# Splitting the expert value-row accumulation between the tensor and vector engines in the groups that overlap the next batch's projection-to-output work

A Trainium2 kernel in raw Bass, reviewed for correctness before it was run.

## The reference

~~~python
import math
import jax, jax.numpy as jnp
from jax import lax
import numpy as np
D_MODEL = 1024
BATCH = 1
SEQ = 1024
DEPTH = 1
D_MIX = D_MODEL
SB_HEADS = 8
HEAD_DIM = 64
SB_WIDTH = SB_HEADS * HEAD_DIM
CONV_GROUPS = 8
CONV_WIDTH = D_MIX - SB_WIDTH
CONV_K = 3
SB_BLOCK = 128
N_KEYS = 128
N_EXPERTS = N_KEYS * N_KEYS
PEER_HEADS = 8
PEER_DK = 256
D_HALF = PEER_DK // 2
PEER_TOPK = 16
PEER_CHUNK = 128
EPS = 1e-6
kernel_name = "hymba_sb_conv_peer_block"
def rmsnorm(x, g):
    xf = x.astype(jnp.float32)
    y = xf * lax.rsqrt(jnp.mean(xf * xf, axis=-1, keepdims=True) + EPS)
    return (y * g.astype(jnp.float32)).astype(x.dtype)
def stick_breaking_attention(q, k, v):
    S = q.shape[2]
    scale = 1.0 / math.sqrt(q.shape[-1])
    outs = []
    for i in range(S // SB_BLOCK):
        t0 = i * SB_BLOCK
        L = t0 + SB_BLOCK
        qb = q[:, :, t0:L].astype(jnp.float32)
        kb = k[:, :, :L].astype(jnp.float32)
        vb = v[:, :, :L].astype(jnp.float32)
        z = jnp.einsum('bhqd,bhkd->bhqk', qb, kb) * scale
        t_pos = t0 + jnp.arange(SB_BLOCK)[:, None]
        s_pos = jnp.arange(L)[None, :]
        mask = s_pos < t_pos
        log_1m = jnp.where(mask, jax.nn.log_sigmoid(-z), 0.0)
        suffix = lax.cumsum(log_1m, axis=3, reverse=True) - log_1m
        a = jnp.where(mask, jnp.exp(jax.nn.log_sigmoid(z) + suffix), 0.0)
        outs.append(jnp.einsum('bhqk,bhkd->bhqd', a, vb))
    return jnp.concatenate(outs, axis=2).astype(q.dtype)
def short_gated_conv(gb, gc, hc, conv_w, conv_b):
    S = hc.shape[1]
    u = gc * hc
    up = jnp.pad(u, ((0, 0), (CONV_K - 1, 0), (0, 0)))
    y = sum(conv_w[j] * up[:, j:j + S] for j in range(CONV_K)) + conv_b
    return gb * y
def peer(xn, wq, keys, u_tab, v_tab):
    B, S, D = xn.shape
    xt = xn.reshape(-1, PEER_CHUNK, D)
    def chunk(xc):
        q = (xc @ wq).reshape(PEER_CHUNK, PEER_HEADS, PEER_DK).astype(jnp.float32)
        s1 = jnp.einsum('thd,hnd->thn', q[..., :D_HALF], keys[0].astype(jnp.float32))
        s2 = jnp.einsum('thd,hnd->thn', q[..., D_HALF:], keys[1].astype(jnp.float32))
        v1, i1 = lax.top_k(s1, PEER_TOPK)
        v2, i2 = lax.top_k(s2, PEER_TOPK)
        cand = (v1[..., :, None] + v2[..., None, :]).reshape(PEER_CHUNK, PEER_HEADS, PEER_TOPK * PEER_TOPK)
        cand_idx = (i1[..., :, None] * N_KEYS + i2[..., None, :]).reshape(PEER_CHUNK, PEER_HEADS, PEER_TOPK * PEER_TOPK)
        best, pos = lax.top_k(cand, PEER_TOPK)
        idx = jnp.take_along_axis(cand_idx, pos, axis=-1)
        g = jax.nn.softmax(best, axis=-1)
        u = u_tab[idx]
        act = jax.nn.gelu(jnp.einsum('td,thkd->thk', xc, u))
        w = g.astype(xc.dtype) * act
        return jnp.einsum('thk,thkd->td', w, v_tab[idx])
    return lax.map(chunk, xt).reshape(B, S, D)
def setup_inputs(seed: int = 0) -> dict:
    key = jax.random.key(seed)
    ks = jax.random.split(key, 14)
    f32 = jnp.float32
    nrm = lambda k, shape, s: jax.random.normal(k, shape, f32) * s
    gain = lambda k, shape: 1.0 + 0.02 * jax.random.normal(k, shape, f32)
    return {
        "x": jax.random.normal(ks[0], (BATCH, SEQ, D_MODEL), f32),
        "mix_norm_g": gain(ks[1], (DEPTH, D_MODEL)),
        "w_in": nrm(ks[2], (DEPTH, D_MODEL, 3 * SB_WIDTH + 3 * CONV_WIDTH), D_MODEL ** -0.5),
        "conv_w": nrm(ks[3], (DEPTH, CONV_K, CONV_WIDTH), 0.5),
        "conv_b": nrm(ks[4], (DEPTH, CONV_WIDTH), 0.02),
        "attn_out_g": gain(ks[5], (DEPTH, SB_WIDTH)),
        "conv_out_g": gain(ks[6], (DEPTH, CONV_WIDTH)),
        "w_out": nrm(ks[7], (DEPTH, D_MIX, D_MODEL), D_MIX ** -0.5),
        "ffn_norm_g": gain(ks[8], (DEPTH, D_MODEL)),
        "peer_wq": nrm(ks[9], (DEPTH, D_MODEL, PEER_HEADS * PEER_DK), D_MODEL ** -0.5),
        "peer_keys": nrm(ks[10], (DEPTH, 2, PEER_HEADS, N_KEYS, D_HALF), D_HALF ** -0.5),
        "peer_u": nrm(ks[11], (DEPTH, N_EXPERTS, D_MODEL), D_MODEL ** -0.5),
        "peer_v": nrm(ks[12], (DEPTH, N_EXPERTS, D_MODEL), 0.5),
        "final_norm_g": gain(ks[13], (D_MODEL,)),
    }
def reference(x, mix_norm_g, w_in, conv_w, conv_b, attn_out_g, conv_out_g, w_out,
              ffn_norm_g, peer_wq, peer_keys, peer_u, peer_v, final_norm_g):
    B, S, D = x.shape
    for layer in range(DEPTH):
        h = rmsnorm(x, mix_norm_g[layer])
        proj = h @ w_in[layer]
        q, k, v, gb, gc, hc = jnp.split(proj, 6, axis=-1)
        heads = lambda t: t.reshape(B, S, SB_HEADS, HEAD_DIM).transpose(0, 2, 1, 3)
        o_attn = stick_breaking_attention(heads(q), heads(k), heads(v))
        o_attn = o_attn.transpose(0, 2, 1, 3).reshape(B, S, SB_WIDTH)
        o_conv = short_gated_conv(gb, gc, hc, conv_w[layer], conv_b[layer])
        mixed = jnp.concatenate([rmsnorm(o_attn, attn_out_g[layer]),
                                 rmsnorm(o_conv, conv_out_g[layer])], axis=-1)
        x = x + mixed @ w_out[layer]
        xn = rmsnorm(x, ffn_norm_g[layer])
        x = x + peer(xn, peer_wq[layer], peer_keys[layer], peer_u[layer], peer_v[layer])
    return rmsnorm(x, final_norm_g)
_drawn_inputs = setup_inputs
def setup_inputs(seed=0):
    import zlib
    import numpy as np
    out = dict(_drawn_inputs(seed))
    spreads = {}
    factors = {}
    for name, (base, spread) in spreads.items():
        noise = np.random.default_rng([zlib.crc32(name.encode()), seed]).standard_normal(out[name].shape)
        drawn = base * np.exp(spread * noise) if base else spread * noise
        out[name] = __import__('jax').numpy.asarray(drawn.astype(out[name].dtype))
    for name, factor in factors.items():
        out[name] = (out[name] * factor).astype(out[name].dtype)
    return out
~~~

## The kernel before

This version passed the check below.

Parts that the change does not touch are left out, as marked.

~~~python
from contextlib import ExitStack
import concourse.bass as bass
from concourse import mybir
F32 = mybir.dt.float32
BF16 = mybir.dt.bfloat16
U32 = mybir.dt.uint32
ALU = mybir.AluOpType
ACT = mybir.ActivationFunctionType
AX_X = mybir.AxisListType.X
P = 128
EPS = 1e-6
GELU_CUBE = 0.044715
GELU_TANH = 0.7978845608028654
LN_SET, TANH_SET = "natural_log_exp_and_others", "exp_and_others"
LOWEST = -3.0e38
MASKED = -1.0e30
D = 1024
KD = D // P
S = 1024
CHUNKS = S // P
BATCHES = [[0], [1, 2], [3, 4, 5], [6, 7]]
TMAX = max(len(b) for b in BATCHES) * P
HEADS, DH = 8, 64
W = HEADS * DH
JW = W // P
PH, TOPK, NKEYS = 8, 16, 128
LISTS = 2 * PH
SLOTS = PH * TOPK
GROUP = 4
GROUPS = SLOTS // GROUP
EARLY_PARTS = 1
PARTS = 3
RING = 2 * GROUP
PE_COLS = 512
BANKS = 6
WSLOTS = 8
KEYS_STAY = 2
KEEP = 4
def proj_tiles():
    return [(kind, j) for j in range(JW) for kind in ("k", "q", "v", "hc", "gc", "gb")]
def att_blocks(c):
    return [(c, half, b) for half in range(2) for b in range(c, -1, -1)]
def heads_per_search(bi):
    return 2 if bi == 0 else 4
def search(at, k, c, h):
    at(k, "dve", "pair_sums", c, h)
    at(k, "dve", "top_pairs", c, h, 0)
    if heads_per_search(batch_of(c)) == 4:
        at(k + 1, "dve", "top_pairs", c, h, 2)
    at(k + 2, "dve", "gate_start", c, h)
    at(k + 2, "act", "gate_exp", c, h)
    at(k + 2, "dve", "look_up", c, h)
    at(k + 3, "dve", "experts", c, h)
def front_steps(bi):
# ... lines 55 to 66 left out
    for i, (kind, j) in enumerate(proj_tiles()):
        at(k, "pe", "proj", bi, i)
        if kind == "gc":
            at(k + 2, "dve", "gate_h", bi, j)
            at(k + 3, "act", "conv_tap2", bi, j)
        elif kind == "gb":
            at(k + 3, "dve", "conv_taps", bi, j)
        else:
            at(k + 2, "act", "store_proj", bi, i)
        k += 1
# ... lines 77 to 80 left out
    for c in chunks:
# ... lines 82 to 97 left out
        at(d + 1, "act", "root_mix", c)
        at(d + 2, "pe", "out_proj", c, 0)
        at(d + 3, "dve", "add_mix", c, 0)
        at(d + 3, "pe", "out_proj", c, 1)
        at(d + 4, "dve", "add_mix", c, 1)
        at(d + 5, "act", "square_x2", c)
# ... lines 104 to 130 left out
COST = {"gate_h": 0.9, "conv_taps": 1.6, "att_soft": 0.8, "att_carry": 0.6, "gain_mix": 1.2, "add_mix": 1.3,
# ... lines 132 to 135 left out
LONG_STEP = 2.0
BY_TOKENS = ("proj", "query", "key_scores", "top_keys", "gate_h", "conv_taps")
def timeline():
# ... lines 139 to 141 left out
    def weight(bi, step):
        time = {"dve": 0.0, "pe": 0.0, "act": 0.0, "sp": 0.0}
        for eng, name, *_ in step:
            scale = len(BATCHES[bi]) * P / TMAX if name in BY_TOKENS else 1.0
            time[eng] += COST.get(name, 0.3) * scale
        return 0.15 + max(time["dve"] / 2.3, time["pe"] / 2.9, time["act"] / 3.5)
# ... lines 148 to 150 left out
    for step in front_steps(0):
        out += phases(step)
        if known:
            for _ in range(EARLY_PARTS):
                if chunk0[early][0] < known:
                    out.append(("group", 0, *chunk0[early]))
                    early += 1
        for eng, name, *args in step:
            if name == "experts":
                if not known:
                    out.append(("front", "sp", "load_chunk", 0))
                known = (args[1] + heads_per_search(0)) * TOPK // GROUP
    steps = {bi: front_steps(bi) for bi in range(1, len(BATCHES))}
    total = {bi: sum(weight(bi, s) for s in st) for bi, st in steps.items()}
# ... lines 165 to 167 left out
    for c in range(CHUNKS):
        busy = next((bi for bi, (a, b) in span.items() if a <= c < b), None)
        if busy is None:
            out.append(("body", c, 0, 1))
            if c > 0:
                out += [("front", "sp", "load_final_gain", c - 1), ("front", "act", "final_root", c - 1),
                        ("front", "dve", "final_scale", c - 1), ("front", "sp", "store_y", c - 1)]
            if c + 1 < CHUNKS:
                out.append(("front", "sp", "load_chunk", c + 1))
            out.append(("body", c, 1, GROUPS // 2 - 2))
            out.append(("body", c, GROUPS // 2 - 1, 1))
        else:
            a, b = span[busy]
            for g in range(GROUPS):
                for part in range(PARTS):
                    done = ((c - a) * GROUPS + g) * PARTS + part + 1 - (early if c == 0 else 0)
                    if done <= 0:
                        continue
                    out.append(("group", c, g, part))
                    goal = total[busy] * (done + 0.01) / ((b - a) * GROUPS * PARTS - (early if c == 0 else 0))
                    while nxt[busy] < len(steps[busy]) and spent[busy] < goal:
                        if part == 1 and dve_time(steps[busy][nxt[busy]]) > LONG_STEP:
                            break
                        spent[busy] += weight(busy, steps[busy][nxt[busy]])
                        out += phases(steps[busy][nxt[busy]])
                        nxt[busy] += 1
                if g == (8 if c + 1 < b else GROUPS - 4):
                    out.append(("front", "sp", "load_chunk", c + 1))
                if g == 0 and c > 0:
                    out += [("front", "sp", "load_final_gain", c - 1), ("front", "act", "final_root", c - 1)]
                if g == 1 and c > 0:
                    out += [("front", "dve", "final_scale", c - 1), ("front", "sp", "store_y", c - 1)]
            if c + 1 == b:
                while nxt[busy] < len(steps[busy]):
                    out += phases(steps[busy][nxt[busy]])
                    nxt[busy] += 1
        out.append(("front", "dve", "final_sum", c))
    c = CHUNKS - 1
    out += [("front", "sp", "load_final_gain", c), ("front", "act", "final_root", c),
            ("front", "dve", "final_scale", c), ("front", "sp", "store_y", c)]
    return out
def wide_groups(line):
    start = {}
    for b in range(1, len(BATCHES)):
        c = BATCHES[b][0] - 1
        found = line.index(("front", "dve", "pair_sums", BATCHES[b][0], 0))
        start[c] = min(g for g in range(GROUPS) if ("group", c, g, 0) in line[found:])
    return start
def batch_of(c):
    return next(i for i, b in enumerate(BATCHES) if c in b)
def bank_uses(name, args):
    if name in ("turn_h", "turn_xn"):
        return [(name, args[0], i) for i in range(2)]
    if name in ("proj", "query", "key_scores"):
        return [(name, *args)]
    if name == "att_z":
        return [("att", args[0])]
    if name == "sum_mix":
        return [("sum", args[0])]
    if name == "out_proj":
        return [("out", *args, part) for part in range(2)]
    return []
def bank_frees(name, args):
    if name == "store_h":
        return [("turn_h", args[0], i) for i in range(2)]
    if name == "store_xn":
        return [("turn_xn", args[0], i) for i in range(2)]
    if name == "store_proj":
        return [("proj", *args)]
    if name == "gate_h":
        return [("proj", args[0], proj_tiles().index(("gc", args[1])))]
    if name == "conv_taps":
        return [("proj", args[0], proj_tiles().index(("gb", args[1])))]
    if name == "att_exp":
        return [("att", args[0])]
    if name == "root_mix":
        return [("sum", args[0])]
    if name == "add_mix":
        return [("out", *args, part) for part in range(2)]
    if name == "store_query":
        return [("query", *args)]
    if name == "top_keys":
        return [("key_scores", *args)]
    return []
def build(nc, x, w_in, w_out, wq, keys, uv, cols_in, g_ffn, g_fin, out):
    line = timeline()
    wide_from = wide_groups(line)
    phases = [ph[1:] for ph in line if ph[0] == "front"]
    use_no, bank_no, before, freed_by, free_count = {}, {}, {}, {}, {"act": 0, "dve": 0}
    turns, holder = {"all": 0, "att": 0, "mix": 0}, {}
    for eng, name, *args in phases:
        for u in bank_uses(name, args):
            use_no[u] = len(use_no)
            pool_of = "att" if u[0] == "att" else "mix" if u[0] in ("sum", "out", "turn_xn") else "all"
            choice = {"all": range(BANKS), "att": range(2, BANKS), "mix": range(2)}[pool_of]
            bank_no[u] = choice[turns[pool_of] % len(choice)]
            turns[pool_of] += 1
            before[u] = holder.get(bank_no[u])
            holder[bank_no[u]] = u
        for u in bank_frees(name, args):
            free_count[eng] += 1
            freed_by[u] = (eng, free_count[eng])
    per_batch = len(proj_tiles()) + KD + LISTS
    n_tiles = per_batch * len(BATCHES)
    loads = [(name, *args) for _, name, *args in phases if name in ("load_x", "load_x_again")]
    x_loads = {what: i + 1 for i, what in enumerate(loads)}
    searches = [(args[0], args[1]) for _, name, *args in phases if name == "experts"]
    search_no = {what: i + 1 for i, what in enumerate(searches)}
    def found(c, h):
        hs = heads_per_search(batch_of(c))
        return search_no[(c, h // hs * hs)]
# ... lines 279 to 284 left out
    with ExitStack() as ctx:
        def sb(name, shape, dt=F32):
            return ctx.enter_context(nc.sbuf_tensor(name, shape, dt))
        def sem(name):
            return ctx.enter_context(nc.semaphore(name))
        ring = sb("ring", [P, RING, 2 * D])
        wpool = sb("wpool", [P, WSLOTS, KD * P])
        kT = sb("kT", [P, JW, S])
# ... lines 293 to 297 left out
        xn = sb("xn", [P, 2, D])
        acc = sb("acc", [P, 2, D])
        lt = sb("lt", [P, 2, 512])
        lb = sb("lb", [P, 2, 512])
# ... lines 302 to 306 left out
        cur_idx = sb("cur_idx", [P, RING], U32)
        diag = sb("diag", [P, 2, GROUP, P])
        ident = sb("ident", [P, P])
        neg_tri = sb("neg_tri", [P, P])
# ... lines 311 to 347 left out
        NPAIR = TOPK * TOPK
# ... lines 349 to 356 left out
        def big(c):
            if c == 0:
                return xn[:, 1, :], acc[:, 1, :]
            return hflat[:, 0:4 * NPAIR], hflat[:, 4 * NPAIR:8 * NPAIR]
        vacc = ctx.enter_context(nc.psum_tensor("vacc", [P, PE_COLS], F32))
        banks = [ctx.enter_context(nc.psum_tensor(f"bank{i}", [P, 512], F32)) for i in range(BANKS)]
        o_ps = ctx.enter_context(nc.psum_tensor("o_ps", [P, 512], F32))
        bank = lambda u: banks[bank_no[u]]
        x2_d = nc.dram_tensor("x2_scratch", (CHUNKS, P, D), F32).ap()
        xn_d = nc.dram_tensor("xn_scratch", (CHUNKS, P, D), F32).ap()
# ... lines 367 to 408 left out
        s_gw = sem("s_gw")
        s_vd = sem("s_vd")
        s_diag = sem("s_diag")
        s_vp = sem("s_vp")
        s_fsum = sem("s_fsum")
        s_fsq = sem("s_fsq")
        s_fg = sem("s_fg")
        s_y = sem("s_y")
        s_out = sem("s_out")
        block = ctx.enter_context(nc.Block())
        N_SMALL = 8
        BODIES = GROUPS // 2
        def lc_of(c):
            return BATCHES[batch_of(c)].index(c)
        def span(c):
            return slice(lc_of(c) * P, (lc_of(c) + 1) * P)
        def is_wide(c, i, q):
            return c in wide_from and 2 * i + q >= wide_from[c]
        def gather_line(eng_group, eng_front, me):
            for kind, *rest in line:
                if kind == "front":
                    if rest[0] == me:
                        eng_front(rest[1], rest[2:])
                elif eng_group is None:
                    continue
                elif kind == "group":
                    c, g, part = rest
                    eng_group(c, g // 2, g % 2, part, g == 0, g == GROUPS - 1)
                else:
                    c, first, count = rest
                    if count == 1:
                        for q in range(2):
                            for part in range(PARTS):
                                eng_group(c, first, q, part, first == 0 and q == 0, first == BODIES - 1 and q == 1)
                    else:
                        yield c, first, count
        @block.sync
        def _(sp):
            sp.dma_start(cols[:, :], cols_in).then_inc(s_const, 16)
            state = {"x": 0, "w": 0}
            def last_use(n):
                bi, i = divmod(n, per_batch)
                if i < len(proj_tiles()):
                    return ("proj", bi, i)
                if i < len(proj_tiles()) + KD:
                    return ("out", BATCHES[bi][-1], 1, 1)
                return ("query", bi, i - len(proj_tiles()) - KD)
            def load_w():
# ... lines 457 to 464 left out
                elif i < len(proj_tiles()) + KD:
                    k = i - len(proj_tiles())
                    src = w_out[0, k * P:(k + 1) * P, :]
                else:
                    t = i - len(proj_tiles()) - KD
                    src = wq[t]
                sp.dma_start(wpool[:, n % WSLOTS, :], src).then_inc(s_w[n % WSLOTS], 16)
            def front(name, args):
                if name == "load_x":
                    c, = args
                    first_of_batch = c == BATCHES[batch_of(c)][0]
                    if c > 0:
                        sp.wait_ge(s_hn, c)
                    if first_of_batch and c > 0:
                        sp.wait_ge(s_full, use_no[("key_scores", batch_of(c) - 1, LISTS - 1)] + 1)
                    sp.dma_start(xb[:, 0, :], x[0, c * P:(c + 1) * P, :]).then_inc(s_x, 16)
                elif name == "load_x_again":
                    c, = args
                    if c > BATCHES[batch_of(c)][0]:
                        sp.wait_ge(s_spx, 32 * c)
                    else:
                        sp.wait_ge(s_hn, BATCHES[batch_of(c)][-1] + 1)
                    sp.dma_start(xb[:, 0, :], x[0, c * P:(c + 1) * P, :]).then_inc(s_x, 16)
# ... lines 488 to 498 left out
                elif name == "load_chunk":
# ... lines 500 to 503 left out
                    if c == 1:
                        sp.wait_ge(s_exp, found(0, PH - 1))
                    sp.wait_ge(s_spx, 32 * (c + 1))
                    sp.dma_start(xn[:, c % 2, :], xn_d[c]).then_inc(s_chunk[c % 2], 16)
                    sp.dma_start(acc[:, c % 2, :], x2_d[c]).then_inc(s_chunk[c % 2], 16)
                elif name == "load_final_gain":
                    c, = args
                    sp.wait_ge(s_fsq, c + 1)
                    sp.dma_start(xn[:, c % 2, :], bcast_rows(g_fin)).then_inc(s_fg, 16)
                elif name == "store_y":
                    c, = args
                    sp.wait_ge(s_y, c + 1)
                    sp.dma_start(out[0, c * P:(c + 1) * P, :], acc[:, c % 2, :]).then_inc(s_out, 16)
            def bcast_rows(g):
                return g.rearrange("o d -> (o d)").partition_broadcast(P)
# ... lines 519 to 541 left out
        def _(pool):
# ... lines 543 to 557 left out
            nc.gpsimd.affine_select(out=bias_m[:, :], in_=bias_m[:, :], compare_op=ALU.is_gt, fill=MASKED, base=0,
                                    pattern=[[1, P]], channel_multiplier=-1).then_inc(s_pool, 1)
            def group(c, i, q, part, first, last):
                if part:
                    return
                n = i + c * BODIES
                h = (2 * i + q) * GROUP // TOPK if isinstance(i, int) else PH - 1
                pool.wait_ge(s_exp, found(c, h))
                used = (n * 2 + q - 2) * GROUP
                very_first = c == 0 and isinstance(i, int) and i == 0
                if not very_first:
                    pool.wait_ge(s_vd, used + 1)
                sl = slice(q * GROUP, (q + 1) * GROUP)
                nc.gpsimd.tensor_copy(cur_idx[:, sl], idx[:, c % KEEP, bass.ds(i * RING + q * GROUP, GROUP)])\
                    .then_inc(s_idx, 1)
                pool.wait_ge(s_idx, n * 2 + q + 1)
                pool.sem_inc(s_go, 1)
                for s in range(q * GROUP, (q + 1) * GROUP):
                    if not very_first:
                        pool.wait_ge(s_vd, used + s % GROUP + 1)
                        pool.wait_ge(s_vp, used + s % GROUP + 1)
                        pool.sem_inc(s_go, 1)
                    nc.gpsimd.indirect_dma_start(ring[:, s, :], None, uv,
                                                 bass.IndirectOffsetOnAxis(ap=cur_idx[:, s:s + 1], axis=0))\
                        .then_inc(s_gat[s], 16)
            for c, first, count in gather_line(group, None, "pool"):
                with pool.Fori(first, first + count) as i:
                    for q in range(2):
                        for part in range(PARTS):
                            group(c, i, q, part, False, False)
        @block.scalar
        def _(act):
# ... lines 590 to 596 left out
                chain["ss"] += 1
                ins.then_inc(s_ss, 1)
                act.wait_ge(s_ss, chain["ss"])
            def inv_root(dst, src, n, done):
                ss(nc.scalar.activation(dst, src, ACT.Ln, bias=eps[:, 0:1], scale=1.0 / n))
                nc.scalar.activation(dst, dst, ACT.Exp, scale=-0.5).then_inc(done, 1)
            def group(c, i, q, part, first, last):
                if part == 0:
                    return
                n = i + c * BODIES
                sl = slice(q * GROUP, (q + 1) * GROUP)
                if part == 1:
                    use_tables(TANH_SET)
                    act.wait_ge(s_gcu, n * 2 + q + 1)
                    nc.scalar.activation(g_th[:, sl], g_cu[:, sl], ACT.Tanh, scale=GELU_TANH * GELU_CUBE)\
                        .then_inc(s_gth, 1)
                    return
                act.wait_ge(s_gw, n * 2 + q + 1)
                for s in range(GROUP):
                    ins = nc.scalar.activation(diag[:, q, s, :], ident[:, :], ACT.Copy,
                                               scale=g_w[:, q * GROUP + s:q * GROUP + s + 1])
                ins.then_inc(s_diag, 1)
            def front(name, args):
                if name in ("norm_x", "att_log", "root_mix", "square_x2", "final_root"):
                    use_tables(LN_SET)
                if name == "norm_x":
                    c, = args
                    bi = batch_of(c)
                    if c == 0:
                        act.wait_ge(s_pool, 8)
                        act.wait_ge(s_const, 16)
                    act.wait_ge(s_x, 16 * x_loads[("load_x", c)])
                    if c - 1 in BATCHES[bi]:
                        act.wait_ge(s_full, use_no[("turn_h", c - 1, 1)] + 1)
                    ss(nc.scalar.activation(xb[:, 1, :], xb[:, 0, :], ACT.Square, accum_out=st[:, 0:1]))
                    ss(nc.scalar.activation(st[:, 1:2], st[:, 0:1], ACT.Ln, bias=eps[:, 0:1], scale=1.0 / D))
                    ss(nc.scalar.activation(st[:, 2:3], st[:, 1:2], ACT.Exp, scale=-0.5))
                    nc.scalar.activation(xb[:, 1, :], xb[:, 0, :], ACT.Copy, scale=st[:, 2:3]).then_inc(s_hn, 1)
                elif name == "store_h":
                    c, = args
                    if c > 0:
                        act.wait_ge(s_exp, found(BATCHES[batch_of(c)][0] - 1, PH - 1))
                    for k in range(KD):
                        u = ("turn_h", c, k // 4)
# ... lines 641 to 646 left out
                elif name == "store_proj":
# ... lines 648 to 650 left out
                    T = len(chunks) * P
                    u = ("proj", bi, t)
                    act.wait_ge(s_full, use_no[u] + 1)
                    src = bank(u)[:, 0:T]
# ... lines 655 to 658 left out
                    elif kind == "v":
                        ins = nc.scalar.activation(vN[:, chunks[0]:chunks[0] + len(chunks), j * P:(j + 1) * P],
                                                   src.rearrange("p (c n) -> p c n", n=P), ACT.Copy)
                    else:
                        if bi + j > 0:
                            act.wait_ge(s_u, bi * JW + j)
                        ins = nc.scalar.activation(hcs[:, 0:T], src, ACT.Copy)
                    ins.then_inc(s_act_free, 1)
                elif name == "conv_tap2":
                    bi, j = args
                    T = len(BATCHES[bi]) * P
# ... lines 670 to 694 left out
                elif name == "square_mix":
                    c, = args
                    act.wait_ge(s_o, att_no[(c, 1, 0)] + 1)
                    act.wait_ge(s_dve_free, freed_by[("proj", batch_of(c), len(proj_tiles()) - 1)][1])
                    if c > BATCHES[batch_of(c)][0]:
                        act.wait_ge(s_full, use_no[("turn_xn", c - 1, 1)] + 1)
# ... lines 701 to 727 left out
                elif name == "store_query":
                    bi, t = args
                    T = len(BATCHES[bi]) * P
# ... lines 731 to 740 left out
                elif name == "final_root":
                    c, = args
                    act.wait_ge(s_fsum, c + 1)
                    ss(nc.scalar.activation(xn[:, c % 2, :], acc[:, c % 2, :], ACT.Square, accum_out=st[:, 11:12]))
                    ss(nc.scalar.activation(st[:, 12:13], st[:, 11:12], ACT.Ln, bias=eps[:, 0:1], scale=1.0 / D))
                    nc.scalar.activation(st[:, 13:14], st[:, 12:13], ACT.Exp, scale=-0.5).then_inc(s_fsq, 1)
            use_tables(LN_SET)
            for c, first, count in gather_line(group, front, "act"):
                use_tables(TANH_SET)
                with act.Fori(first, first + count) as i:
                    for q in range(2):
                        for part in range(PARTS):
                            group(c, i, q, part, False, False)
        @block.tensor
        def _(pe):
# ... lines 756 to 758 left out
                return bank(u)
            def w_tile(n):
                pe.wait_ge(s_w[n % WSLOTS], 16 * (n // WSLOTS + 1))
                return wpool[:, n % WSLOTS, :]
            def freed(u):
                eng, count = freed_by[u]
                pe.wait_ge(s_act_free if eng == "act" else s_dve_free, count)
            def group(c, i, q, part, first, last):
                if part != 2:
                    return
                n = i + c * BODIES
                if first and c > 0:
                    pe.wait_ge(s_fsum, c)
                wide = is_wide(c, i, q)
                first_wide = wide and 2 * i + q == wide_from[c]
                if first_wide:
                    pe.wait_ge(s_gain, BATCHES[batch_of(c) + 1][-1] + 1)
                pe.wait_ge(s_diag, n * 2 + q + 1)
                for s in range(GROUP):
                    ins = nc.tensor.matmul(vacc[:, :], diag[:, q, s, :], ring[:, q * GROUP + s, D:D + PE_COLS],
                                           start=first and s == 0, stop=last and s == GROUP - 1,
                                           skip_group_check=True)
                    if wide:
                        ins = nc.tensor.matmul(o_ps[:, :], diag[:, q, s, :], ring[:, q * GROUP + s, D + PE_COLS:2 * D],
                                               start=first_wide and s == 0, stop=last and s == GROUP - 1,
                                               skip_group_check=True)
                    ins.then_inc(s_vp, 1)
            def front(name, args):
                if name in ("turn_h", "turn_xn"):
                    c, = args
                    if name == "turn_h":
                        pe.wait_ge(s_hn, c + 1)
                    else:
                        pe.wait_ge(s_xn2, c + 1)
                    for i in range(2):
                        b = take((name, c, i))
                        for k in range(4):
                            ins = nc.tensor.transpose(b[:, k * P:(k + 1) * P],
                                                      xb[:, 1, (4 * i + k) * P:(4 * i + k + 1) * P], ident[:, :])
                        ins.then_inc(s_full, 1)
                elif name == "proj":
                    bi, t = args
                    kind, j = proj_tiles()[t]
                    chunks = BATCHES[bi]
                    T = len(chunks) * P
                    if t == 0:
                        freed(("turn_h", chunks[-1], 1))
                    b = take(("proj", bi, t))
                    w = w_tile(wt_proj(bi, t))
                    if kind == "v":
                        for lc in range(len(chunks)):
                            for k in range(KD):
                                ins = nc.tensor.matmul(b[:, lc * P:(lc + 1) * P], hT[:, k, lc * P:(lc + 1) * P],
                                                       w[:, k * P:(k + 1) * P], start=k == 0, stop=k == KD - 1)
                    else:
                        for k in range(KD):
                            ins = nc.tensor.matmul(b[:, 0:T], w[:, k * P:(k + 1) * P], hT[:, k, 0:T],
                                                   start=k == 0, stop=k == KD - 1)
                    ins.then_inc(s_full, 1)
                elif name == "att_z":
                    m, = args
                    c, half, kb = m
                    if half == 0 and kb == c:
                        freed(("proj", batch_of(c), proj_tiles().index(("v", JW - 1))))
                    b = take(("att", m))
                    rows = slice(half * DH, (half + 1) * DH)
# ... lines 825 to 829 left out
                elif name == "att_suffix":
# ... lines 831 to 835 left out
                    if kb == c:
                        for i in range(4):
                            nc.tensor.matmul(b[:, i * P:(i + 1) * P], ident[:, :], bias_m[:, :], start=False,
                                             stop=False, skip_group_check=True)
                    else:
                        pe.wait_ge(s_carry, carry_no[(c, half, kb + 1)])
                        nc.tensor.matmul(b[:, :], neg_one[:, :].broadcast_to([P, P]), rs[:, 0:512], start=False, stop=False,
# ... lines 843 to 845 left out
                elif name == "att_out":
                    m, = args
                    c, half, kb = m
                    freed(("att", m))
                    if c > 0 and kb == c and half == 0:
                        pe.wait_ge(s_sq, c)
                        pe.wait_ge(s_gain, c)
# ... lines 853 to 863 left out
                elif name == "sum_mix":
# ... lines 865 to 872 left out
                    ins.then_inc(s_full, 1)
                elif name == "out_proj":
                    c, n = args
                    pe.wait_ge(s_gain, c + 1)
# ... lines 877 to 884 left out
                elif name == "query":
                    bi, t = args
                    T = len(BATCHES[bi]) * P
# ... lines 888 to 895 left out
                elif name == "key_scores":
                    bi, t = args
                    if t == 0 and bi < KEYS_STAY:
                        pe.wait_ge(s_keyload, 16)
                    elif t == 0:
                        pe.wait_ge(s_keysin, 16 * (bi - KEYS_STAY + 1))
                    keysT = key_dst if bi < KEYS_STAY else xbflat.rearrange("p (t n) -> p t n", t=LISTS)
                    freed(("query", bi, t))
                    b = take(("key_scores", bi, t))
# ... lines 905 to 908 left out
            pe.wait_ge(s_pool, 8)
            for c, first, count in gather_line(group, front, "pe"):
                with pe.Fori(first, first + count) as i:
                    for q in range(2):
                        for part in range(PARTS):
                            group(c, i, q, part, False, False)
        @block.vector
        def _(dve):
            n_tk = [0]
            n_mx = [0]
            def count(ins):
                n_tk[0] += 1
                ins.then_inc(s_tk, 1)
            def passed():
                dve.wait_ge(s_tk, n_tk[0])
            def tkc(ins):
                count(ins)
                passed()
            def group(c, i, q, part, first, last):
                n = i + c * BODIES
                G = n * 2 + q
                sl = slice(q * GROUP, (q + 1) * GROUP)
                if part == 2:
                    weights(G, sl)
                    if is_wide(c, i, q):
                        dve.sem_inc(s_vd, GROUP)
                    else:
                        add_rows(c, G, q, first)
                    return
                if first and part == 0:
                    dve.wait_ge(s_chunk[c % 2], 32 * (c // 2 + 1))
                half = q * GROUP + part * GROUP // 2
                for s in range(half, half + GROUP // 2):
                    dve.wait_ge(s_gat[s], (n + 1) * 16)
                    ins = nc.vector.tensor_tensor_reduce(out=ring[:, s, 0:D], in0=ring[:, s, 0:D],
                                                         in1=xn[:, c % 2, :], scale=1.0, scalar=0.0, op0=ALU.mult,
                                                         op1=ALU.add, accum_out=dots[:, s:s + 1])
                if part == 0:
                    return
                ins.then_inc(s_dot, 1)
                dve.wait_ge(s_dot, G + 1)
                xx = dots[:, sl]
                nc.vector.tensor_tensor(g_sq[:, sl], xx, xx, ALU.mult).then_inc(s_gsq, 1)
                nc.vector.tensor_tensor(g_xg[:, sl], xx, gate[:, c % KEEP, bass.ds(i * RING + q * GROUP, GROUP)],
                                        ALU.mult).then_inc(s_gxg, 1)
                dve.wait_ge(s_gsq, G + 1)
                nc.vector.scalar_tensor_tensor(out=g_cu[:, sl], in0=g_sq[:, sl], scalar=1.0 / GELU_CUBE, in1=xx,
                                               op0=ALU.add, op1=ALU.mult).then_inc(s_gcu, 1)
            def weights(G, sl):
                dve.wait_ge(s_gth, G + 1)
                dve.wait_ge(s_gxg, G + 1)
                nc.vector.scalar_tensor_tensor(out=g_w[:, sl], in0=g_th[:, sl], scalar=1.0, in1=g_xg[:, sl],
                                               op0=ALU.add, op1=ALU.mult).then_inc(s_gw, 1)
            def add_rows(c, G, q, first):
                dve.wait_ge(s_gw, G + 1)
                for k in range(GROUP):
                    if not (first and c == 0 and k == 0):
                        dve.wait_ge(s_vd, G * GROUP + k)
                    s = q * GROUP + k
                    nc.vector.scalar_tensor_tensor(out=acc[:, c % 2, PE_COLS:D], in0=ring[:, s, D + PE_COLS:2 * D],
                                                   scalar=g_w[:, s:s + 1], in1=acc[:, c % 2, PE_COLS:D],
                                                   op0=ALU.mult, op1=ALU.add).then_inc(s_vd, 1)
            def front(name, args):
                if name == "gate_h":
                    bi, j = args
                    T = len(BATCHES[bi]) * P
                    u = ("proj", bi, proj_tiles().index(("gc", j)))
                    hc = ("proj", bi, proj_tiles().index(("hc", j)))
                    dve.wait_ge(s_full, use_no[u] + 1)
                    dve.wait_ge(s_act_free, freed_by[hc][1])
                    if bi + j > 0:
                        dve.wait_ge(s_cv, 2 * (bi * JW + j))
                        before = (bi, j - 1) if j else (bi - 1, JW - 1)
                        gb = ("proj", before[0], proj_tiles().index(("gb", before[1])))
                        dve.wait_ge(s_dve_free, freed_by[gb][1])
                    if bi + j == 0:
                        dve.wait_ge(s_tail0, 1)
                    nc.vector.tensor_copy(cu[:, 0:2], tail[:, j, :])
                    nc.vector.tensor_tensor(cu[:, 2:2 + T], bank(u)[:, 0:T], hcs[:, 0:T], ALU.mult)\
# ... lines 988 to 990 left out
                elif name == "conv_taps":
                    bi, j = args
                    T = len(BATCHES[bi]) * P
                    u = ("proj", bi, proj_tiles().index(("gb", j)))
                    n = bi * JW + j
                    dve.wait_ge(s_tap2, n + 1)
# ... lines 997 to 1024 left out
                elif name == "att_carry":
# ... lines 1026 to 1030 left out
                    if kb == c:
                        ins = nc.vector.tensor_copy(rs[:, 0:512], lb[:, n % 2, :])
                    else:
                        dve.wait_ge(s_carry, carry_no[(c, half, kb + 1)])
                        ins = nc.vector.tensor_tensor(rs[:, 0:512], rs[:, 0:512], lb[:, n % 2, :], ALU.add)
# ... lines 1036 to 1178 left out
                elif name == "final_sum":
                    c, = args
                    dve.wait_ge(s_vp, (c + 1) * SLOTS)
                    dve.wait_ge(s_vd, (c + 1) * SLOTS)
                    if c in wide_from:
# ... lines 1184 to 1199 left out
_ARGS = ["x", "w_in", "w_out", "peer_wq", "peer_keys", "uv", "cols", "ffn_norm_g", "final_norm_g"]
def kernel(**inputs):
# ... lines 1202 to 1215 left out
    for name in _ARGS:
        a = _np.ascontiguousarray(data[name])
        arrays[f"in_{name}"] = a
        args.append(nc.dram_tensor(f"in_{name}", a.shape, mybir.dt.from_np(a.dtype), kind="ExternalInput").ap())
    out = nc.dram_tensor("out", (1, S, D), F32, kind="ExternalOutput").ap()
# ... lines 1221 to 1224 left out
~~~

## The change

While the next batch's projections, attention and output projection run, the tensor engine is the busier engine. In those "narrow" groups it therefore takes the low 512 value columns of only `PE_SLOTS_NARROW = 2` of the four slots. The vector engine adds the other two slots over all 1024 columns straight into `acc`, and ScalarE builds only two diagonals. The count of `s_vp` is topped up so that every group still adds four and all existing waits keep their numbers.

~~~diff
--- before.py
+++ after.py
@@ -31,8 +31,9 @@
 EARLY_PARTS = 1
 PARTS = 3
 RING = 2 * GROUP
 PE_COLS = 512
+PE_SLOTS_NARROW = 2
 BANKS = 6
 WSLOTS = 8
 KEYS_STAY = 2
 KEEP = 4
@@ -212,8 +213,15 @@
         c = BATCHES[b][0] - 1
         found = line.index(("front", "dve", "pair_sums", BATCHES[b][0], 0))
         start[c] = min(g for g in range(GROUPS) if ("group", c, g, 0) in line[found:])
     return start
+def narrow_groups(line):
+    found = set()
+    for b in range(1, len(BATCHES)):
+        first = line.index(("front", "pe", "proj", b, 0))
+        last = line.index(("front", "pe", "out_proj", BATCHES[b][-1], 1))
+        found |= {ph[1:3] for ph in line[first:last] if ph[0] == "group" and ph[3] == 0}
+    return found
 def batch_of(c):
     return next(i for i, b in enumerate(BATCHES) if c in b)
 def bank_uses(name, args):
     if name in ("turn_h", "turn_xn"):
@@ -251,8 +259,9 @@
     return []
 def build(nc, x, w_in, w_out, wq, keys, uv, cols_in, g_ffn, g_fin, out):
     line = timeline()
     wide_from = wide_groups(line)
+    narrow = narrow_groups(line)
     phases = [ph[1:] for ph in line if ph[0] == "front"]
     use_no, bank_no, before, freed_by, free_count = {}, {}, {}, {}, {"act": 0, "dve": 0}
     turns, holder = {"all": 0, "att": 0, "mix": 0}, {}
     for eng, name, *args in phases:
@@ -423,8 +432,10 @@
         def span(c):
             return slice(lc_of(c) * P, (lc_of(c) + 1) * P)
         def is_wide(c, i, q):
             return c in wide_from and 2 * i + q >= wide_from[c]
+        def pe_slots(c, i, q):
+            return PE_SLOTS_NARROW if isinstance(i, int) and (c, 2 * i + q) in narrow else GROUP
         def gather_line(eng_group, eng_front, me):
             for kind, *rest in line:
                 if kind == "front":
                     if rest[0] == me:
@@ -611,9 +622,9 @@
                     nc.scalar.activation(g_th[:, sl], g_cu[:, sl], ACT.Tanh, scale=GELU_TANH * GELU_CUBE)\
                         .then_inc(s_gth, 1)
                     return
                 act.wait_ge(s_gw, n * 2 + q + 1)
-                for s in range(GROUP):
+                for s in range(pe_slots(c, i, q)):
                     ins = nc.scalar.activation(diag[:, q, s, :], ident[:, :], ACT.Copy,
                                                scale=g_w[:, q * GROUP + s:q * GROUP + s + 1])
                 ins.then_inc(s_diag, 1)
             def front(name, args):
@@ -773,17 +784,19 @@
                 first_wide = wide and 2 * i + q == wide_from[c]
                 if first_wide:
                     pe.wait_ge(s_gain, BATCHES[batch_of(c) + 1][-1] + 1)
                 pe.wait_ge(s_diag, n * 2 + q + 1)
-                for s in range(GROUP):
+                for s in range(pe_slots(c, i, q)):
                     ins = nc.tensor.matmul(vacc[:, :], diag[:, q, s, :], ring[:, q * GROUP + s, D:D + PE_COLS],
                                            start=first and s == 0, stop=last and s == GROUP - 1,
                                            skip_group_check=True)
                     if wide:
                         ins = nc.tensor.matmul(o_ps[:, :], diag[:, q, s, :], ring[:, q * GROUP + s, D + PE_COLS:2 * D],
                                                start=first_wide and s == 0, stop=last and s == GROUP - 1,
                                                skip_group_check=True)
                     ins.then_inc(s_vp, 1)
+                if pe_slots(c, i, q) < GROUP:
+                    pe.sem_inc(s_vp, GROUP - pe_slots(c, i, q))
             def front(name, args):
                 if name in ("turn_h", "turn_xn"):
                     c, = args
                     if name == "turn_h":
@@ -932,9 +945,9 @@
                     weights(G, sl)
                     if is_wide(c, i, q):
                         dve.sem_inc(s_vd, GROUP)
                     else:
-                        add_rows(c, G, q, first)
+                        add_rows(c, G, q, first, pe_slots(c, i, q))
                     return
                 if first and part == 0:
                     dve.wait_ge(s_chunk[c % 2], 32 * (c // 2 + 1))
                 half = q * GROUP + part * GROUP // 2
@@ -958,16 +971,17 @@
                 dve.wait_ge(s_gth, G + 1)
                 dve.wait_ge(s_gxg, G + 1)
                 nc.vector.scalar_tensor_tensor(out=g_w[:, sl], in0=g_th[:, sl], scalar=1.0, in1=g_xg[:, sl],
                                                op0=ALU.add, op1=ALU.mult).then_inc(s_gw, 1)
-            def add_rows(c, G, q, first):
+            def add_rows(c, G, q, first, by_pe):
                 dve.wait_ge(s_gw, G + 1)
                 for k in range(GROUP):
                     if not (first and c == 0 and k == 0):
                         dve.wait_ge(s_vd, G * GROUP + k)
                     s = q * GROUP + k
-                    nc.vector.scalar_tensor_tensor(out=acc[:, c % 2, PE_COLS:D], in0=ring[:, s, D + PE_COLS:2 * D],
-                                                   scalar=g_w[:, s:s + 1], in1=acc[:, c % 2, PE_COLS:D],
+                    lo = PE_COLS if k < by_pe else 0
+                    nc.vector.scalar_tensor_tensor(out=acc[:, c % 2, lo:D], in0=ring[:, s, D + lo:2 * D],
+                                                   scalar=g_w[:, s:s + 1], in1=acc[:, c % 2, lo:D],
                                                    op0=ALU.mult, op1=ALU.add).then_inc(s_vd, 1)
             def front(name, args):
                 if name == "gate_h":
                     bi, j = args
~~~

## The check

The check is the build for the chip, then a run in the instruction-level simulator with its race detector on. The run must end, and the outputs must be finite and agree with the reference within bounds. The ways it can end:

A. it passes
B. a data race: two accesses to the same memory (SBUF, PSUM or DRAM) that nothing orders, a PSUM bank conflict among them
C. a semaphore race: a wait that different increments can meet, or an increment or clear that is not ordered with a wait and can change what the wait sees
D. deadlock or hang: instructions wait on each other for ever, whether the build finds the cycle, the simulator stops, or the run times out
E. NaN or inf turns up in an output or on the way
F. wrong values: finite, but they differ from the reference by more than the check allows
G. a read of memory that was never written or still holds another tile's data, or an access out of bounds
H. the build refuses the kernel: no space, an operand or instruction that the hardware rules do not allow, or a check of the builder such as low-precision accumulation
I. the chip stops the program with an error

## The review, before the run

**Which groups are narrow.** `narrow_groups` collects `(c, g)` pairs from the shared `line`, and `pe_slots` is a pure function of those pairs. ScalarE, TensorE and VectorE therefore agree for each group, even when a boundary falls between parts 0 and 2. Loop bodies with a register index return `GROUP`, and those chunks emit "body" entries, so they are never in the set. Safe.

**Narrow against wide.** Wide groups begin after `pair_sums` of the next batch. Narrow ones end at `out_proj` of that batch's last chunk, which must come earlier. The sets are disjoint, so no wide group drops `o_ps` rows. Safe.

**Column coverage.** Slots 0 and 1 put columns 0:512 in `vacc` and 512:1024 in `acc`. Slots 2 and 3 use `lo = 0`, so `acc[:, c % 2, 0:D]` takes all of them. `acc` already holds x2 when the first group has passed `s_chunk`. The in-place chain is ordered by `dve.wait_ge(s_vd, G * GROUP + k)`. Only the fp32 summation order and rounding change. Safe.

**PSUM flags.** `start=first and s == 0` still fires, because slot 0 always stays on TensorE. `stop=last and s == GROUP - 1` never fires if group 31 of a chunk is narrow, which is likely for chunk 1. The Trainium skill's PSUM page says the last flag has no observable effect, and `skip_group_check=True` is set. Small risk.

**diag.** ScalarE writes `diag[:, q, 0:2]`, TensorE reads the same two, and the last write raises `s_diag`. Safe.

**Totals of `s_vp`.** A narrow group gives 1 + 1 + 2 = 4. `final_sum` waits for `(c + 1) * SLOTS`. TensorE cannot start the next chunk before `s_fsum`, so that total needs every increment, the last matmul's included. No count is short, so no hang.

**Intermediate values of `s_vp`: the place that deserves the least trust.** Take a narrow group G, with `s_vp` at 4G before it. The two matmuls each raise it by 1 on completion. Then `pe.sem_inc(s_vp, GROUP - pe_slots(c, i, q))` adds 2, with no wait between it and the matmuls.

The PSUM page says that semaphore operations run on the sequencer. The sequencer waits only for earlier instructions to be dispatched, not completed. TensorE's queue is 64 deep, and in these groups it also holds projection and attention matmuls. The +2 can thus land before either value matmul has finished.

Pool, for group G+2, has `used = 4G` and waits `pool.wait_ge(s_vp, used + s % GROUP + 1)`:
- Slot 0 needs 4G+1, which matmul 0 or the bare +2 can meet.
- Slot 1 needs 4G+2, which the two matmuls or the bare +2 can meet.
- Slot 2 needs 4G+3, which the +2 and one matmul can meet; TensorE does not read that slot.
- Slot 3 needs 4G+4, normally the full set.

So the waits for slots 0 and 1 no longer name the matmul that reads the slot. The following `indirect_dma_start(ring[:, s, :], ...)` may overwrite value rows that matmul has yet to stream.

No other chain closes this. `s_vd` comes from VectorE's own adds, which do not depend on TensorE. `s_diag` orders the matmul's start only, and `s_exp` is older.

The existing `dve.sem_inc(s_vd, GROUP)` is different. It follows `dve.wait_ge(s_gth, G + 1)`, which passes through ScalarE back to a VectorE instruction issued after the previous group's adds. The earlier `s_vd` increments are therefore done by then. The new TensorE increment has no such wait.

A wait on `s_vp` for `4G + 2` before the `sem_inc`, or putting the surplus on the last matmul, would close it.

The doubt is whether the detector keeps the sequencer's increment apart from the engine's completions. If it treats the TensorE stream as completing in order, `sem_inc` included, the version passes. If it keeps them apart, the ambiguous wait should surface at or before the overwritten `ring` slot.

Chances: A 30%, B 19%, C 41%, D 2%, E 1%, F 3%, G 1%, H 2%, I 1%.

Forecast: C

## The result

The version failed with a semaphore race.

~~~text
SemaphoreRace: Pool (I-795) waits for semaphore $160 s_vp >= 25, which can be met by PE (I-10165) (incremented it to 25) and also by PE (I-10167) (incremented it to 28): on hardware the wait may pass after either.
~~~

## The repair

A later version passed the same check. Against the failing version:

~~~diff
--- before.py
+++ after.py
@@ -213,18 +213,20 @@
         c = BATCHES[b][0] - 1
         found = line.index(("front", "dve", "pair_sums", BATCHES[b][0], 0))
         start[c] = min(g for g in range(GROUPS) if ("group", c, g, 0) in line[found:])
     return start
 def narrow_groups(line):
     found = set()
     for b in range(1, len(BATCHES)):
         first = line.index(("front", "pe", "proj", b, 0))
         last = line.index(("front", "pe", "out_proj", BATCHES[b][-1], 1))
+        if len(BATCHES[b]) <= len(BATCHES[b - 1]):
+            continue
         found |= {ph[1:3] for ph in line[first:last] if ph[0] == "group" and ph[3] == 0}
     return found
 def batch_of(c):
     return next(i for i, b in enumerate(BATCHES) if c in b)
 def bank_uses(name, args):
     if name in ("turn_h", "turn_xn"):
         return [(name, args[0], i) for i in range(2)]
     if name in ("proj", "query", "key_scores"):
         return [(name, *args)]
@@ -787,21 +789,19 @@
                 pe.wait_ge(s_diag, n * 2 + q + 1)
                 for s in range(pe_slots(c, i, q)):
                     ins = nc.tensor.matmul(vacc[:, :], diag[:, q, s, :], ring[:, q * GROUP + s, D:D + PE_COLS],
                                            start=first and s == 0, stop=last and s == GROUP - 1,
                                            skip_group_check=True)
                     if wide:
                         ins = nc.tensor.matmul(o_ps[:, :], diag[:, q, s, :], ring[:, q * GROUP + s, D + PE_COLS:2 * D],
                                                start=first_wide and s == 0, stop=last and s == GROUP - 1,
                                                skip_group_check=True)
-                    ins.then_inc(s_vp, 1)
-                if pe_slots(c, i, q) < GROUP:
-                    pe.sem_inc(s_vp, GROUP - pe_slots(c, i, q))
+                    ins.then_inc(s_vp, 1 if s + 1 < pe_slots(c, i, q) else GROUP - s)
             def front(name, args):
                 if name in ("turn_h", "turn_xn"):
                     c, = args
                     if name == "turn_h":
                         pe.wait_ge(s_hn, c + 1)
                     else:
                         pe.wait_ge(s_xn2, c + 1)
                     for i in range(2):
                         b = take((name, c, i))
~~~

## Which parts matter

Each of these was run through the same check:

- only the part of the repair at lines 222 to 222 (from `found |= {ph[1:3] for ph in line[first:last] if ph[0] == "group" and p`) of the failing version: failed with a semaphore race, as before
- only the part of the repair at lines 796 to 798 (from `ins.then_inc(s_vp, 1)`) of the failing version: passed the check

## Why

**The fault.** In a narrow group TensorE issues two value matmuls. Each carries `ins.then_inc(s_vp, 1)`. The change then adds a bare increment:

`pe.sem_inc(s_vp, GROUP - pe_slots(c, i, q))`

That increment is worth 2 and is attached to no matmul. Nothing between the matmuls and this line waits for them to complete.

**The arithmetic of the message.** Every group adds four to `s_vp`, so `s_vp` stands at 4G before group G. The tool names 25 and 28. The only G that gives 25 on the first matmul is 6, where 4G = 24.

- Matmul for slot 0: 24 to 25. This is PE (I-10165).
- Matmul for slot 1: 25 to 26. The message does not list it.
- The bare increment of 2: 26 to 28. This is PE (I-10167).

The waiter is Pool. For group 8 it computes `used = (n * 2 + q - 2) * GROUP`, which is 6 * 4 = 24. For ring slot 0 it runs `pool.wait_ge(s_vp, used + s % GROUP + 1)`, so it waits for 25. Groups 6 and 8 both have q = 0, so they share ring slot 0, and both lie in chunk 0.

The simulator happened to see 25 first and 28 last. The bare increment is not ordered after the first matmul's completion. If it lands first, `s_vp` goes from 24 to 26, and the wait for 25 passes with neither matmul done. Slot 1's wait for 26 passes too. The wait therefore no longer proves that TensorE has finished reading `ring[:, q * GROUP + s, D:D + PE_COLS]`. The line it guards is the `indirect_dma_start` that overwrites `ring[:, s, :]`.

In the version before, each of a group's four slots raised `s_vp` by 1 on the completion of its last matmul, and that version passed.

**The repair.** The part that matters replaces both increments by

`ins.then_inc(s_vp, 1 if s + 1 < pe_slots(c, i, q) else GROUP - s)`

With two slots, s = 0 adds 1 and s = 1 adds 4 - 1 = 3. With four slots, s = 3 adds 4 - 3 = 1, as before. The total stays four per group. In a narrow group 4G+1 is reached only by the first matmul's completion, and 4G+2 to 4G+4 only by the second's. This is a cure and not a silencing, because every wait now stands on a completed matmul. The waits for slots 2 and 3 stand on the second matmul too, although TensorE does not read those slots. That part alone passed the check.

The other part, `if len(BATCHES[b]) <= len(BATCHES[b - 1]):` with `continue`, has nothing to do with the fault. Batch sizes are 1, 2, 3, 2, so it only drops the narrow groups of the last batch. The failing trip lies in chunk 0, where the next batch is batch 1. That part alone failed with a semaphore race as before.

**Not settled.** The message does not say why I-10166 is missing. It fits a detector that takes matmul completions as ordered among themselves and the bare increment as separate, but that is inferred. Whether a `pe.wait_ge` on `s_vp` before the bare increment would also pass is not run. No run shows a row being overwritten.

## On a chip

The fault can do harm on a chip: the Trainium skill's PSUM page says a sequencer-only semaphore increment can fire while an earlier matmul is still in flight, so Pool could start a gather into value rows that TensorE has yet to read, giving wrong sums with no error. How often the gather would arrive in time to do so is not shown, since the gather has its own start-up delay and nothing above was run on a chip.

## The review in hindsight

The review was right in its letter and in the place. The deciding step was to go past the total of `s_vp`, which is still four per group, and to ask which increments can meet each intermediate value. It wrote that slot 0 "needs 4G+1, which matmul 0 or the bare +2 can meet". The message is that sentence with G = 6: a wait for 25, met by a matmul at 25 or by the increment that ends at 28.

It then looked for another chain that would order the gather after the matmul, and ruled out `s_vd`, `s_diag` and `s_exp` by name. It also separated the new increment from the older `dve.sem_inc(s_vd, GROUP)`. That line stays in the version that passed, which supports the distinction.

One of its two suggested fixes, "putting the surplus on the last matmul", is the part of the repair that passed alone.

Its remaining doubt, 30% on a pass, was whether the detector treats a sequencer increment as ordered with the engine's completions. The result settles that for a bare increment placed behind matmuls without a wait.

## What to carry to other kernels

When a change reduces the number of instructions that raise a semaphore and tops up the count, check every intermediate value that some wait uses, and not only the total. An increment issued by itself, with nothing in front of it that waits for the earlier engine instructions to complete, need not follow their completion, so it can meet a wait meant for one of them. The repair that passed puts the surplus on the completion of the last matmul that still does the work; elsewhere, check that the instruction which carries the surplus completes after the others it counts for.
